# A change to a kernel

A Trainium2 kernel in raw Bass. Each change is traced through the code before it is run; then its result is given, and at the end why.

## The inputs

From the reference program:

~~~python
D_MODEL = 1024
BATCH = 1
SEQ = 1024
DEPTH = 1
CHUNK = 64
N_MIXERS = 3
N_HEADS = 16
HEAD_DIM = D_MODEL // N_HEADS
Q_BLOCK = 128
SG_CHUNK = 128
SG_WIDTH = D_MODEL
SG_GROUPS = 8
SG_GROUP_DIM = SG_WIDTH // SG_GROUPS
CONV_WIDTH = 31
D_FF = 4 * D_MODEL
N_A = (DEPTH + 2) // N_MIXERS
N_B = (DEPTH + 1) // N_MIXERS
N_C = DEPTH // N_MIXERS
EPS = 1e-6
D_MIX = D_MODEL
D_POOL = D_MIX // 4
POOL_WINDOWS = (2, 4, 8, 16)
N_POOL_GROUPS = len(POOL_WINDOWS)
POOL_GROUP = D_POOL // N_POOL_GROUPS
D_RWKV = D_MIX - D_POOL
HEAD_SIZE = 64
N_RWKV_HEADS = D_RWKV // HEAD_SIZE
D_DECAY_LORA = 64
D_AAA_LORA = 64
D_GATE_LORA = 128
D_RWKV_IN = 3 * D_RWKV + D_DECAY_LORA + D_AAA_LORA + D_GATE_LORA
D_IN = D_POOL + D_RWKV_IN
N_GROUPS = 4
EXPERTS_PER_GROUP = 8
N_EXPERTS = N_GROUPS * EXPERTS_PER_GROUP
TOP_K = 2
D_EXPERT = D_MODEL // 4
ROW_BLOCK = 128
LN_EPS = 1e-5
LNX_EPS = 64e-5
DEEPNORM_ALPHA = (2.0 * DEPTH) ** 0.25
DEEPNORM_BETA = (8.0 * DEPTH) ** -0.25
def setup_inputs(seed=0):
    out = dict(first_inputs(seed))
    for name, value in second_inputs(seed + 1).items():
        if name != "x":
            out[name + "_2"] = value
    return out
def setup_inputs(seed=0):
    import zlib
    import numpy as np
    out = dict(_drawn_inputs(seed))
    spreads = {}
    factors = {'norm_mix': 4.219,
     'fox_q_norm': 5.695,
     'fox_k_norm': 6.257,
     'a0_2': 4.622,
     'k_k_2': 23.644,
     'k_a_2': 3.193,
     'lnx_b_2': 28.92,
     'ln1_b_2': 3.768,
     'router_group_b_2': 4.998,
     'router_expert_b_2': 7.635,
     'ln2_b_2': 5.52,
     'w_up_2': 4.148,
     'lnx_g_2': 3.401}
    for name, (base, spread) in spreads.items():
        noise = np.random.default_rng([zlib.crc32(name.encode()), seed]).standard_normal(out[name].shape)
        drawn = base * np.exp(spread * noise) if base else spread * noise
        out[name] = __import__('jax').numpy.asarray(drawn.astype(out[name].dtype))
    for name, factor in factors.items():
        out[name] = (out[name] * factor).astype(out[name].dtype)
    return out
~~~

## The kernel

This version passes the check below. Parts that the changes do not touch are left out, as marked.

~~~python
from contextlib import ExitStack
import concourse.bass as bass
from concourse import mybir
F32 = mybir.dt.float32
BF16 = mybir.dt.bfloat16
I32 = mybir.dt.int32
U32 = mybir.dt.uint32
ALU = mybir.AluOpType
ACT = mybir.ActivationFunctionType
AX = mybir.AxisListType
P = 128
S = 1024
D = 1024
# ... lines 14 to 16 left out
HEADS = 16
# ... lines 18 to 30 left out
    def sb(self, name, shape, dt=F32):
        return self.stack.enter_context(self.nc.sbuf_tensor(f"{self.tag}_{name}", shape, dt))
    def ps(self, name, shape, dt=F32):
        return self.stack.enter_context(self.nc.psum_tensor(f"{self.tag}_{name}", shape, dt))
    def sem(self, name):
        handle = self.stack.enter_context(self.nc.semaphore(f"{self.tag}_{name}"))
        USED.append(handle)
        return handle
# ... lines 39 to 52 left out
def constants(nc, scope):
# ... lines 54 to 58 left out
    with Scope(nc, "cst") as c, nc.Block() as block:
        cleared = c.sem("cleared")
# ... lines 61 to 80 left out
        last = nc.tensor.matmul(pmod[:, m:m + 1], lhsT=acc[m // KT][:, (m % KT) * P:(m % KT + 1) * P],
                                rhs=ones[:, 0:1], start=True, stop=True)
# ... lines 83 to 86 left out
def first_columns_of_modulation(nc, dve, bank, cols, modc, finished):
    shift, scale = turned_rows(bank)
    bias, norm = KT, 7 * KT
# ... lines 90 to 97 left out
def modulation_columns(nc, dve, pmod, cols, n, modc, finished):
    bias, norm = KT + 3 * n * KT, KT + (6 + n) * KT
# ... lines 100 to 106 left out
def stage_norm_qkv(nc, x, cols1, w_ada, w_f, b_f, w_qkv, qk_gain, main, xres, modc, cols, silu, hT, wf, fb, ss, f_rows, gates, norm, gain, ident):
# ... lines 108 to 118 left out
    BLOCKS_OF = {"c11": (0, 0), "c22": (1, 1), "c21": (1, 0), "c12": (0, 1)}
    SQUARES = ("c11", "c22", "c21", "c12")
    with Scope(nc, "qkv") as s:
# ... lines 122 to 124 left out
        ps = s.ps("ps", [P, 8, NB])
# ... lines 126 to 167 left out
        with nc.Block() as block:
# ... lines 169 to 188 left out
            def _(pe):
                def product(c, i, name):
# ... lines 191 to 197 left out
                    t1, t2 = i * P, NB + i * P
# ... lines 199 to 214 left out
                def turn(r):
# ... lines 216 to 280 left out
            def _(act):
                def squares(c, i, name):
# ... lines 283 to 286 left out
                    t2, n2 = BLOCKS_OF[name]
# ... lines 288 to 329 left out
                for k in ON_ACT:
                    nc.scalar.activation(hT[:, k, :], hT[:, k, :], ACT.Identity, scale=modc[:, 0, 0, k:k + 1],
                                         bias=modc[:, 0, 1, k:k + 1]).then_inc(shifted_a, 1)
# ... lines 333 to 349 left out
            def _(dve):
# ... lines 351 to 370 left out
                def block_of(c, i, name):
                    t2, n2 = BLOCKS_OF[name]
# ... lines 373 to 377 left out
                def reduce_squares(c, i, name):
                    t2, n2 = BLOCKS_OF[name]
# ... lines 380 to 522 left out
        self.at = {}
    def add(self, *key):
        self.at[key] = len(self.at)
# ... lines 526 to 549 left out
def stage_attention(nc, x, xres, qkv, norm, gain, tail, f_rows, w_ada, w_o, silu, ada_acc, ident, ident16, future16):
    first = attention_turns()
    with Scope(nc, "att") as s:
# ... lines 553 to 560 left out
        wa = s.sb("wa", [P, 2, D])
        score = s.ps("score", [P, 4, NB])
        turn = s.ps("turn", [P, 2, NB])
# ... lines 564 to 578 left out
        with nc.Block() as block:
# ... lines 580 to 755 left out
            def _(act):
# ... lines 757 to 775 left out
                def exps(g, h):
# ... lines 777 to 779 left out
                    nc.scalar.activation(logits[g % 2][:, h, 0:(i + 1) * P], logits[g % 2][:, h, 0:(i + 1) * P], ACT.Exp,
                                         scale=-1.0, bias=nmax[:, g % 4, h, last:last + 1],
# ... lines 782 to 803 left out
            def _(pool):
                def stage(p):
                    for w in range(2):
                        heads = slice(w * HEADS + 2 * p, w * HEADS + 2 * p + 2)
# ... lines 808 to 825 left out
def finish_pass(nc, dve, C, gate, xres, t1, ended, base, copied):
# ... lines 827 to 832 left out
    def row(c, t, n, from_step):
        cs = slice(n * NB, (n + 1) * NB)
        dve.wait_ge(ended, from_step)
        scaled = step(nc.vector.tensor_tensor(c, c, gate[:, cs], ALU.mult))
# ... lines 837 to 866 left out
def stage_out_mlp(nc, main, tail, early, w1, w2, w_head, xres, ada_acc, b_ada, cols, modc, gates, ones, ident):
# ... lines 868 to 872 left out
    with Scope(nc, "mlp") as s:
# ... lines 874 to 878 left out
        ps = s.ps("ps", [P, 8, NB])
# ... lines 880 to 918 left out
        up, down, taken, part, squared = s.sem("up"), s.sem("down"), s.sem("taken"), s.sem("part"), s.sem("squared")
# ... lines 920 to 974 left out
        with nc.Block() as block:
# ... lines 976 to 1018 left out
            def _(pe):
# ... lines 1020 to 1024 left out
                def out_product(q, name):
# ... lines 1026 to 1028 left out
                    t1, t2 = 2 * q, 2 * q + 1
# ... lines 1030 to 1033 left out
                    rows, cols_of = {"m1": (main[:, t1, 0:NB], WO11), "m2": (main[:, t1, NB:D], WO21), "m5": (OS1, OT1),
# ... lines 1035 to 1102 left out
                def down_product(g, j, name):
                    t1, t2 = ((2 * (g % 2) + e) * P for e in range(2))
# ... lines 1105 to 1108 left out
                    T, S = down_sum[j % 2][0:3], down_sum[j % 2][3]
# ... lines 1110 to 1174 left out
            def _(act):
# ... lines 1176 to 1192 left out
                def take_h(half, c):
                    act.wait_ge(turned, half * KT + c + 1)
                    b = turn_bank(c) if half else 4 + c % 4
                    nc.scalar.activation(hT[:, c, half * NB:(half + 1) * NB], ps[:, b, :], ACT.Identity,
                                         scale=modc[:, 1, 0, c:c + 1], bias=modc[:, 1, 1, c:c + 1]).then_inc(h_taken, 1)
# ... lines 1198 to 1240 left out
            def _(dve):
                def sums_of(n):
                    A11, A12, A21, A22 = (w1s[:, n % 2, k0:k0 + HK, f * P:(f + 1) * P]
                                          for f, k0 in ((0, 0), (0, HK), (1, 0), (1, HK)))
                    S = [sums[n % 2][:, i, :].rearrange("p (k f) -> p k f", k=HK) for i in range(4)]
# ... lines 1246 to 1271 left out
                def add(n, name, out, product, other):
                    dve.wait_ge(up, up_at(n, product))
# ... lines 1274 to 1296 left out
                def down_sums(g, j, i, x):
                    at = FPAIRS * g + j
                    T, S = down_sum[j % 2][0:3], down_sum[j % 2][3]
# ... lines 1300 to 1309 left out
                    else:
                        dve.wait_ge(up, 7 * FPAIRS * (g // 2 + 1))
# ... lines 1312 to 1317 left out
                    else:
                        t1, t2 = ((2 * (g % 2) + e) * P for e in range(2))
# ... lines 1320 to 1450 left out
PAIRS = 6
HS = 64
NPAR = 10
MU_R, MU_K, MU_V, W0, A0, K_K, K_A, R_K, LNX_G, LNX_B = range(NPAR)
WIN = 64
WPAIRS = S // P // 2
LEVELS = 6
# ... lines 1458 to 1461 left out
class Steps:
    def __init__(self, sem, names):
        self.sem, self.names = sem, names.split()
    def at(self, i, name):
        return i * len(self.names) + self.names.index(name) + 1
class Early:
    def __init__(self, scope, par_all):
        self.par_all = par_all
        self.ws = scope.sb("ws", [P, 3, KT, P])
        self.up = scope.sb("up", [P, 3, P])
        self.gains = scope.sb("gains", [P, PAIRS * P])
        self.cst = scope.sb("cst", [P, 4 + LEVELS + 1, WIN])
        self.head_of = scope.sb("head_of", [P, 2])
        self.keep = scope.sb("keep", [P, 2 * P])
def stage_pool(nc, main, tail, early, head_cols, pool_w, inv_count, lora_in, gate, xres, y_dram, ident, pre, A):
# ... lines 1477 to 1479 left out
    with Scope(nc, "pool") as s:
# ... lines 1481 to 1484 left out
        ps = s.ps("ps", [P, 8, NB])
# ... lines 1486 to 1493 left out
        mm, copied, cleared, ended = s.sem("mm"), s.sem("copied"), s.sem("cleared"), s.sem("ended")
# ... lines 1495 to 1498 left out
        with nc.Block() as block:
            @block.sync
            def _(sp):
                sp.dma_start(hc[:], head_cols).then_inc(c_in, 16)
                sp.dma_start(pw[:], pool_w).then_inc(c_in, 16)
                sp.dma_start(ic[:], inv_count).then_inc(c_in, 16)
                sp.dma_start(pre.par_all[:], A["unit_cols"]).then_inc(pre_in, 16)
                sp.dma_start(pre.up[:], A["lora_up"][0]).then_inc(pre_in, 16)
# ... lines 1507 to 1509 left out
                sp.dma_start(pre.head_of[:], A["head_consts"]).then_inc(pre_in, 16)
# ... lines 1511 to 1553 left out
            def _(act):
                def take(half, n):
                    act.wait_ge(mm, place(half, n) + 1)
                    nc.scalar.copy(z[:, n, PAD + half * NB:PAD + (half + 1) * NB], ps[:, place(half, n), :]).then_inc(copied, 1)
                def scale_pooled(half, n):
                    i = 2 * half + POOLED.index(n)
                    act.wait_ge(pooled, i + 1)
                    nc.scalar.activation(mixed[:, n, half * NB:(half + 1) * NB], ps[:, i, :], ACT.Identity,
                                         scale=hc[:, 2 + n:3 + n]).then_inc(scaled, 1)
                for n in GROUP_ORDER:
                    take(0, n)
                for c in range(KT):
                    act.wait_ge(x_turned, c + 1)
                    nc.scalar.copy(xT[:, c, 0:NB], ps[:, 4 + c % 4, :]).then_inc(x_taken, 1)
# ... lines 1568 to 1570 left out
                nc.scalar.activation(lora_in[:, 1, :], lora_in[:, 1, :], ACT.Sigmoid).then_inc(bent, 1)
                act.wait_ge(lora, 4)
                nc.scalar.activation(lora_in[0:HS, 0, :], lora_in[0:HS, 0, :], ACT.Tanh).then_inc(bent, 1)
# ... lines 1574 to 1582 left out
            def _(dve):
# ... lines 1584 to 1618 left out
                nc.vector.memset(z[:, :, 0:PAD], 0.0).then_inc(cleared, 1)
                nc.vector.memset(acc[:, :, 0:PAD], 0.0).then_inc(cleared, 1)
                dve.wait_ge(ended, 15)
                dve.wait_ge(cleared, 2)
# ... lines 1623 to 1630 left out
def stage_rwkv(nc, ps, main, tail, early, pre, w_rkv, lora_up, ln_rows, lora_in, w_mix, ident):
    UT = 2 * P
    UNITS = PAIRS * WPAIRS
    NW = UT // WIN
    HALVES = P // WIN
    MID = WIN // 2 - 1
    TOP = LEVELS - 1
# ... lines 1638 to 1646 stand in the diff
        Z = s.sb("Z", [P, 3, UT + 1])
        rkv = s.sb("rkv", [P, 3, UT])
        R, K, V = (rkv[:, n, :] for n in range(3))
        T0, LW, L, LM, SA, AG, RK, KK, SQ, EP, EN, EX = (
            early[:, n * UT:(n + 1) * UT] for n in range(12))
        ends = s.sb("ends", [P, NW + 1])
# ... lines 1653 to 1659 stand in the diff
        KB = s.sb("KB", [P, 2, 2, P])
        tm = s.sb("tm", [P, 2, 3, P])
        GM = tail[:, 1536:2560].rearrange("p (h w n c) -> p h w n c", h=2, w=2, n=4)
        TI = tail[:, 0:256].rearrange("p (u c) -> p u c", u=4)
        TX = tail[:, 256:512].rearrange("p (u c) -> p u c", u=4)
# ... lines 1665 to 1675 left out
        mv = s.sb("mv", [P, 4, 2])
        rstd = s.sb("rstd", [P, 3, 4])
        def mixed(u):
            n = min(u, UNITS - 1)
            return mixT[:, 2 + n // WPAIRS, n % WPAIRS * UT:(n % WPAIRS + 1) * UT]
# ... lines 1681 to 1697 stand in the diff
        pe_y = Steps(s.sem("pe_norm"), "back")
        act_y = Steps(s.sem("act_norm"), "y_root n0 n1 n2 n3")
        dve_y = Steps(s.sem("dve_norm"), "s0 s1 s2 s3 a0 a1 a2 a3 y_eps y_inv y_nb y_out")
        pool_y = Steps(s.sem("pool_norm"), "y_g y_bv")
        pool_a = Steps(s.sem("pool_make"), "rk")
        def units():
            return [(2 * h + w, w, h) for h in range(2) for w in range(2)]
        def rows(e):
            return slice(e * WIN, (e + 1) * WIN)
        def heads(h):
            return slice(h * HS, (h + 1) * HS)
# ... lines 1709 to 1714 left out
        def wait(eng, steps, unit, name):
            if not (isinstance(unit, int) and unit < 0):
                eng.wait_ge(steps.sem, steps.at(unit, name))
        def each_unit(eng, body, around_last=None):
            for q in range(-1, UNITS + 1):
                last = q % WPAIRS == WPAIRS - 1
                nxt = q + 1 < UNITS
# ... lines 1722 to 1726 left out
        with nc.Block() as block:
            @block.sync
            def _(sp):
                for n in range(2):
                    sp.dma_start(main[:, :, D + n * NB:D + (n + 1) * NB], w_mix[n]).then_inc(mix_in, 16)
                for p in range(1, PAIRS):
                    for n in (1, 0, 2):
                        sp.wait_ge(pe_a.sem, pe_a.at((p - 1) * WPAIRS + WPAIRS - 1, "rkv"[n]))
                        sp.dma_start(ws[:, n, :, :], w_rkv[p][:, n, :, :]).then_inc(w_in[n], 16)
                        if n == 0:
                            sp.wait_ge(pe_a.sem, pe_a.at((p - 1) * WPAIRS + WPAIRS - 1, "g"))
                            sp.dma_start(up[:], lora_up[p]).then_inc(up_in, 16)
                sp.wait_ge(mix_in, 32)
                sp.wait_ge(pe_a.sem, pe_a.at(UNITS - 1, "g"))
                for n in range(2):
                    sp.dma_start(lora_in[:, n, :], ln_rows[n].partition_broadcast(P)).then_inc(rows_in, 16)
                sp.wait_ge(rows_in, 32)
            @block.tensor
            def _(pe):
                A_BANK, B_BANK = 6, 7
                def body(q, col, new_pair, prev, win, nxt):
# ... lines 1748 to 1760 stand in the diff
                        for k in range(KT):
                            last = nc.tensor.matmul(ps[:, B_BANK, 0:UT], lhsT=ws[:, 1, k, :], rhs=columns(k, slice(0, P)),
                                                    start=(k == 0), stop=(k == KT - 1))
                        last.then_inc(pe_a.sem, 1)
                    def project(n, halves):
# ... lines 1766 to 1768 left out
                        if 0 in halves:
                            if new_pair:
                                pe.wait_ge(w_in[n], 16 * new_pair)
                            if n == 0:
                                wait(pe, act_a, u, "a")
                            else:
                                wait(pe, act_a, u, "g")
                                if win:
# ... lines 1777 to 1782 stand in the diff
                        if 2 * KT - 1 in halves:
                            last.then_inc(pe_a.sem, 1)
                    def gram(w):
                        for n in range(2):
                            at = (2 * w + n) * 2 * WIN
                            for i, h, e in quarters(w):
                                last = nc.tensor.matmul(ps[rows(e), 2 + h, at:at + 2 * WIN].rearrange("p (a b) -> p a b", a=2),
                                                        lhsT=KB[heads(h), w, 1 - n, rows(e)],
                                                        rhs=AR[heads(h), u % 2, :, w * P + e * WIN:w * P + (e + 1) * WIN],
                                                        start=True, stop=True)
# ... lines 1793 to 1803 stand in the diff
                                                     V[:, w * P:(w + 1) * P])):
                                last = nc.tensor.transpose(ps[:, w, n * P:(n + 1) * P], src, ident[:])
# ... lines 1806 to 1813 stand in the diff
                        wait(pe, act_w, y, "y1")
                        nc.tensor.matmul(ps[:, B_BANK, UT:2 * UT], lhsT=up[:, 2, :], rhs=lora_in[:, 1, bass.ds(col, UT)],
                                         start=True, stop=True).then_inc(pe_a.sem, 1)
                        project_keys()
                    if win:
                        wait(pe, act_w, q, "b3")
                        wait(pe, dve_w, q, "gk")
                        for i, w, h, e, to in crossed():
# ... lines 1822 to 1838 stand in the diff
                            project(2, range(0, 1))
                        if l == 4:
                            project(2, range(4, 8))
                        if l == 5:
                            if prev:
                                if nxt:
                                    wait(pe, dve_a, u, "n2")
                                elif win:
                                    wait(pe, dve_w, q, "bon")
# ... lines 1848 to 1862 left out
                    for l in range(1, LEVELS):
                        if win:
                            wait(pe, dve_w, q, f"ti{l - 1}")
# ... lines 1866 to 1868 left out
                            last.then_inc(pe_w.sem, 1)
                        between(l)
                        if win:
                            wait(pe, act_w, q, f"x{l}")
                            if l == 1:
                                wait(pe, act_w, q, "tx_1")
                            else:
                                wait(pe, dve_w, q, f"tx{l - 1}")
                            if l == TOP and nxt:
                                wait(pe, dve_a, u, "r_z")
# ... lines 1879 to 1885 left out
                            last.then_inc(pe_w.sem, 1)
                        behind(l)
                    project(2, range(13, 16))
                    if not win:
                        if nxt:
                            wait(pe, dve_a, u, "R")
                            for w in range(2):
                                last = gram(w)
                            last.then_inc(pe_a.sem, 1)
                        return
                    wait(pe, dve_w, q, f"tx{TOP}")
                    wait(pe, act_w, q, "aw1")
                    if prev:
                        wait(pe, dve_y, y, "y_out")
                    elif nxt:
                        wait(pe, dve_a, u, "n2")
                    for tile in range(2):
# ... lines 1903 to 1906 left out
                        last.then_inc(pe_w.sem, 1)
# ... lines 1908 to 1929 left out
                    def e_state(n):
# ... lines 1931 to 1933 left out
                        last.then_inc(pe_w.sem, 1)
                    def y_state(n):
                        for h in range(2):
                            last = nc.tensor.matmul(y_out(h, n // HALVES, n % HALVES), lhsT=QT[heads(h), n, :], rhs=ST[heads(h), n, :],
                                                    start=False, stop=True)
                        return last
                    if nxt:
                        wait(pe, act_a, u, "v")
                    else:
                        wait(pe, act_w, y, "y1")
                    y_from_v(0)
                    wait(pe, act_w, q, "gh0")
                    e_from_v(0)
                    wait(pe, act_w, q, "gh1")
                    for w in range(2):
                        for i, h, e in quarters(w):
# ... lines 1950 to 1956 stand in the diff
                            last = nc.tensor.matmul(ps[heads(h), e, w * HS:(w + 1) * HS], lhsT=GH[rows(e), i, 0, :],
                                                    rhs=tm[rows(e), w, 0, heads(h)], start=True, stop=True)
                    last.then_inc(pe_w.sem, 1)
                    y_from_h(0)
                    e_from_h(0).then_inc(pe_w.sem, 1)
                    wait(pe, act_w, q, "z")
# ... lines 1963 to 1985 stand in the diff
                        gram(1).then_inc(pe_a.sem, 1)
# ... lines 1987 to 1993 stand in the diff
                        wait(pe, act_w, UNITS - 1, "y1")
                        wait(pe, dve_w, UNITS - 1, "st3")
                        wait(pe, dve_y, (PAIRS - 1) * WPAIRS, "y_out")
# ... lines 1997 to 2003 stand in the diff
            def _(act):
                def body(q, col, new_pair, prev, win, nxt):
                    u, y = q + 1, q - 1
                    def make(*args, **kw):
                        if nxt:
                            nc.scalar.activation(*args, **kw).then_inc(act_a.sem, 1)
                    def copy(steps, dst, src):
                        nc.scalar.copy(dst, src).then_inc(steps.sem, 1)
                    def bank(b):
                        return ps[:, b, 0:UT]
                    def x_out(l):
                        if win:
                            wait(act, pe_w, q, f"x{l}")
                            if l == 1:
# ... lines 2018 to 2029 stand in the diff
                            copy(act_w, AW[rows(1 - e), 2:4, 0, :], ps[rows(e), 0:2, HS:P])
                        for w in range(2):
                            for h in range(2):
                                nc.scalar.activation(tm[:, w, 0, heads(h)], ps[:, w, P + h * HS:P + (h + 1) * HS], ACT.Identity,
                                                     scale=n2[:, w, h:h + 1]).then_inc(act_w.sem, 1)
                        wait(act, dve_w, q, "tx0")
                        for e in range(2):
                            copy(act_w, TX[rows(1 - e), 2:4, :], XS[rows(e), 2:4, :])
                    if nxt:
                        wait(act, pe_a, u, "k")
                        copy(act_a, Z[:, 1, 1:], bank(7))
                        copy(act_a, mixed(u), ps[:, 7, UT:2 * UT])
                    if win:
                        wait(act, pe_w, q, "ak_v")
# ... lines 2044 to 2046 left out
                    if nxt:
                        wait(act, dve_a, u, "kk")
# ... lines 2049 to 2059 left out
                    if nxt:
                        wait(act, pe_a, u, "r")
                        copy(act_a, Z[:, 0, 1:], bank(6))
                    if prev:
                        wait(act, dve_y, y, "y_nb")
                        for n in range(4):
                            nc.scalar.activation(YN[:, n // 2, n % 2, :], Y[:, n // 2, n % 2, :], ACT.Identity,
                                                 scale=rstd[:, 1, n:n + 1], bias=rstd[:, 2, n:n + 1]).then_inc(act_y.sem, 1)
                    x_out(4)
                    x_out(5)
                    if nxt:
                        wait(act, pe_a, u, "v")
                        copy(act_a, Z[:, 2, 1:], bank(7))
                    if win:
                        for w in range(2):
                            wait(act, pe_w, q, f"gh{w}")
                            copy(act_w, GH[:].rearrange("p (h w) a d -> p h w (a d)", w=2)[:, :, w, :],
                                 ps[:, 4 - 2 * w:6 - 2 * w, 0:P])
                        wait(act, pe_w, q, "z")
                        copy(act_w, ZT[:].rearrange("p (w e) d -> p w e d", e=HALVES),
                             ps[:, 0:HALVES, 0:2 * HS].rearrange("p e (w d) -> p w e d", w=2))
# ... lines 2081 to 2086 stand in the diff
                def body(q, col, new_pair, prev, win, nxt):
                    u, y = q + 1, q - 1
                    tt = nc.gpsimd.tensor_tensor
                    if prev:
                        gain = gains[:, (y // WPAIRS) * P:(y // WPAIRS + 1) * P].unsqueeze(1).to_broadcast([P, 2, P])
# ... lines 2092 to 2094 left out
                        wait(pool, pool_w, y, "bv")
# ... lines 2096 to 2098 left out
                    if win:
                        wait(pool, dve_w, q, "bon")
                        wait(pool, act_w, q, "b3")
                        tt(BV[:], tm[:, :, 2, :].rearrange("p w (h d) -> p w h d", h=2),
                           bon[:].unsqueeze(3).to_broadcast([P, 2, 2, HS]), ALU.mult).then_inc(pool_w.sem, 1)
                    if nxt:
                        wait(pool, dve_a, u, "r")
                        tt(RK[:], R, K, ALU.mult).then_inc(pool_a.sem, 1)
                each_unit(pool, body)
            @block.vector
            def _(dve):
                tt, ts, stt = nc.vector.tensor_tensor, nc.vector.tensor_scalar, nc.vector.scalar_tensor_tensor
                copy, rec, put = nc.vector.tensor_copy, nc.vector.reciprocal, nc.vector.copy_predicated
                block_of = [m.bitcast(U32).unsqueeze(1).unsqueeze(1).to_broadcast([P, 2, 2, WIN]) for m in level]
                def by_head(a):
                    return a[:].rearrange("p (h w) t -> p h w t", h=2)
                def windows(a):
# ... lines 2116 to 2123 stand in the diff
                        if nxt:
                            if need:
                                wait(dve, dve_a, u, need)
                            ins_of(*args, **kw).then_inc(dve_a.sem, 1)
                    def norm(need, ins_of, *args, **kw):
# ... lines 2129 to 2132 left out
                    def window(need, ins_of, *args, **kw):
                        if win:
                            if need:
                                wait(dve, dve_w, q, need)
                            ins_of(*args, **kw).then_inc(dve_w.sem, 1)
                    def get(steps, unit, name, exists):
                        if exists:
                            wait(dve, steps, unit, name)
                    def t_in(l):
                        if l < TOP:
                            get(pe_w, q, f"t{l}", win)
                            window(None, put, by_head(TI), block_of[l],
                                   ps[:, 2:4, 0:2 * WIN].rearrange("p h (w t) -> p h w t", w=2))
                            window(f"ti{l}", nc.vector.transpose, tail[:, 256:384], tail[:, 0:128])
                            for e in range(2):
                                window(None, nc.vector.transpose, tail[rows(1 - e), 384:512], tail[rows(e), 128:256])
                        else:
# ... lines 2150 to 2159 stand in the diff
                    for w in range(2):
                        for h in range(2):
                            window(None, stt, out=GM[:, h, w, 0:2, :].rearrange("p a b -> p (a b)"),
                                   in0=ps[:, 2 + h, 4 * w * WIN:(4 * w + 2) * WIN],
                                   scalar=n2[:, w, h:h + 1], in1=causal[:, 0:2 * WIN], op0=ALU.mult, op1=ALU.mult)
# ... lines 2165 to 2172 left out
                    window("tx0_0", nc.vector.transpose, tail[:, 0:128], tail[:, 256:384])
                    window("tx0", nc.vector.transpose, tail[:, 128:256], tail[:, 640:768])
                    get(act_w, y, "y1", prev)
                    for n in range(4):
                        norm(None, nc.vector.bn_stats, stats[:, n, :], Y[:, n // 2, n % 2, :])
# ... lines 2178 to 2186 stand in the diff
                    make("scan", tt, windows(LM), windows(L), windows(L)[:, :, MID:MID + 1].to_broadcast([P, NW, WIN]), ALU.subtract)
                    make("lm", tt, EX[:], LM[:], LW[:], ALU.subtract)
                    make("lm", copy, ends[:, 1:NW + 1], windows(LM)[:, :, WIN - 1])
                    make("ends", tt, fac_log[:], ends[:, 0:NW], windows(L)[:, :, MID], ALU.add)
                    make("fac", copy, ends[:, 0:1], ends[:, NW:NW + 1])
                    if new_pair is not None:
                        wait(dve, dve_a, u - 1, "carry")
                        nc.vector.memset(Z[:, :, 0:1], 0.0).then_inc(zeroed, 1)
# ... lines 2195 to 2210 stand in the diff
                    norm("y_inv", stt, out=rstd[:, 2, :], in0=mv[:, :, 0], scalar=-1.0, in1=rstd[:, 1, :], op0=ALU.mult, op1=ALU.mult)
                    t_in(3)
# ... lines 2213 to 2220 stand in the diff
                        wait(dve, act_a, y, "g")
                        wait(dve, pe_y, y, "back")
                        norm(None, stt, out=gate_then_out, in0=ps[:, 5, 0:UT], scalar=par_all[:, y * NPAR + LNX_B:y * NPAR + LNX_B + 1],
                             in1=gate_then_out, op0=ALU.add, op1=ALU.mult)
                    t_in(5)
# ... lines 2226 to 2229 left out
                    make("k_a", tt, KB[:, :, 0, :], K.rearrange("p (w t) -> p w t", w=2), tiles(EN), ALU.mult)
# ... lines 2231 to 2255 left out
                    else:
                        window("st2", ts, STF[:], ST[:, NW - 1, :], fac_exp[:, 0:1], None, ALU.mult)
                        get(pe_w, q, "e3", win)
                        window("stf3", stt, out=ST[:, 0, :], in0=ps[:, HALVES - 1, 0:HS], scalar=fac_exp[:, 0:1], in1=STF[:],
                               op0=ALU.mult, op1=ALU.add)
                    get(act_a, u, "fac", nxt)
# ... lines 2262 to 2268 stand in the diff
    for c in range(2):
        done(nc.vector.bn_stats(stats[:, c, :], src[:, c * NB:(c + 1) * NB]))
    done(nc.vector.bn_aggr(mv[:, 0:2], stats[:].rearrange("p a b -> p (a b)")))
    nc.vector.tensor_scalar(mv[:, 2:3], mv[:, 1:2], LN_EPS, None, ALU.add).then_inc(root_ready, 1)
    dve.wait_ge(rooted, n + 1)
# ... lines 2274 to 2303 left out
def stage_mix_route(nc, ps, mixT, ws, rows, hres, h_dram, w_router, b_router, counts_in, tok_of_row, routing, w_gu, w_d, gu, dn,
# ... lines 2305 to 2309 left out
    with Scope(nc, "mixr") as s:
# ... lines 2311 to 2335 left out
        with nc.Block() as block:
# ... lines 2337 to 2350 left out
            def _(pe):
# ... lines 2352 to 2356 left out
                def turn(t):
# ... lines 2358 to 2437 left out
            def _(dve):
                step = [0]
                tt, ts, stt, red, ttr = (nc.vector.tensor_tensor, nc.vector.tensor_scalar, nc.vector.scalar_tensor_tensor,
# ... lines 2441 to 2478 left out
                def find_slot(t):
# ... lines 2480 to 2493 left out
                    for c in range(2):
                        ts(slot[:, c, t % 2, :], iota_p, pos[:, c, t:t + 1], None, ALU.is_equal).then_inc(slotted_half, 1)
# ... lines 2496 to 2519 left out
def stage_experts_combine(nc, h_dram, w_gu, w_d, gu, dn, xg, over, tok_of_row, routing, y_dram, room, rows, diag, hres, dest, wgt, ln_rows,
                          out_rows, ident):
    NW = 4
    RING = 4
    with Scope(nc, "ex") as s:
# ... lines 2525 to 2540 left out
        ps = s.ps("ps", [P, 2 * RING, NB])
        px, pg, ph, py = (ps[:, 2 * n:2 * n + 2, :] for n in range(4))
# ... lines 2543 to 2564 left out
        with nc.Block() as block:
            @block.sync
            def _(sp):
# ... lines 2568 to 2574 left out
                for n in range(2):
                    sp.dma_start(rows[:, n, :], ln_rows[n].partition_broadcast(P)).then_inc(r_in, 16)
# ... lines 2577 to 2654 left out
            def _(pe):
# ... lines 2656 to 2660 left out
                def up(ring, b, n):
# ... lines 2662 to 2808 left out
            def _(dve):
# ... lines 2810 to 2841 left out
                tt, ts, red, stt = (nc.vector.tensor_tensor, nc.vector.tensor_scalar, nc.vector.tensor_reduce,
# ... lines 2843 to 2941 left out
def first_program(nc, A, scope, xres, f_rows, consts):
# ... lines 2943 to 2956 left out
    tail = scope.sb("tail", [P, 7 * NB])
# ... lines 2958 to 2968 left out
            ps = x.ps("ps", [P, 8, NB])
# ... lines 2970 to 2988 left out
def layouts_second(np, I):
# ... lines 2990 to 3000 left out
    pool_w = np.zeros((P, 2, P), np.float32)
# ... lines 3002 to 3005 left out
    up = np.zeros((PAIRS, P, 3, P), np.float32)
# ... lines 3007 to 3020 left out
    heads = (a[:, None] // 64 == np.arange(2)[None, :]).astype(np.float32)
# ... lines 3022 to 3055 left out
def kernel(**inputs):
# ... lines 3057 to 3059 left out
    I = {k: np.asarray(v) for k, v in inputs.items()}
    L = {**layouts_first(np, I), **layouts_second(np, I), **layouts_third(np, I)}
    nc = _bacc.Bacc("TRN2", target_bir_lowering=False, num_devices=1)
    arrays, A = {}, {}
    for name, a in L.items():
        a = np.ascontiguousarray(a)
        arrays[f"in_{name}"] = a
        A[name] = nc.dram_tensor(f"in_{name}", a.shape, mybir.dt.from_np(a.dtype), kind="ExternalInput").ap()
    out = nc.dram_tensor("out_0", (1, S, D), F32, kind="ExternalOutput").ap()
    h_rows = nc.dram_tensor("h_rows", (S, D), F32, kind="Internal").ap()
    f_rows = nc.dram_tensor("f_rows", (HEADS, S), F32, kind="Internal").ap()
    y_rows = nc.dram_tensor("y_rows", (ROWS, D), F32, kind="Internal").ap()
    USED.clear()
    with Scope(nc, "all") as g:
        consts = constants(nc, g)
        xres = g.sb("xres", [P, TT, D])
        main, tail, early, gates, norm = first_program(nc, A, g, xres, f_rows, consts)
# ... lines 3077 to 3080 left out
~~~

## The check

Each version is built for the chip and then run in the instruction-level simulator with its race detector on. The run must end, and the outputs must be finite and agree with the reference within bounds. A version can fail by a data race, a semaphore race, a deadlock, NaN or inf, wrong values, a read of memory that it has not written, or a refusal by the build. The simulator fills memory that was never written with NaN and refuses most reads of bytes that still belong to an earlier tile.

## Change 1, to the kernel above

~~~diff
--- before.py
+++ after.py
@@ -1638,9 +1638,9 @@
     with Scope(nc, "rwkv") as s:
         ws, up, par_all, gains, cst, head_of, keep = pre.ws, pre.up, pre.par_all, pre.gains, pre.cst, pre.head_of, pre.keep
         xT, mixT = main[:, :, 2 * D:3 * D], main[:, :, 0:D]
-        par = s.sb("par", [P, NPAR])
-        half = s.sb("half", [P, 4])
-        one_ka = s.sb("one_ka", [P, 1])
+        halves = tail[:, 768:768 + UNITS * NPAR]
+        rest_ka = tail[:, 1024:1024 + UNITS * NPAR]
+        rk_all = tail[:, 1280:1280 + 2 * UNITS].rearrange("p (u h) -> p u h", h=2)
         causal = cst[:, 0:4, :].rearrange("p a b -> p (a b)")
         level = [cst[:, 4 + n, :] for n in range(LEVELS)]
         same_place = cst[:, 4 + LEVELS, :]
@@ -1653,7 +1653,6 @@
         fac_log = s.sb("fac_log", [P, NW])
         fac_exp = s.sb("fac_exp", [P, NW])
         fac_in = s.sb("fac_in", [P, NW - 1])
-        rk_of = s.sb("rk_of", [P, 2])
         n2 = s.sb("n2", [P, 2, 2])
         bon = s.sb("bon", [P, 2, 2])
         AR = early[:, 12 * UT:16 * UT].rearrange("p (a b c) -> p a b c", a=2, b=2)
@@ -1681,17 +1680,17 @@
         w_in = [s.sem("w_in_r"), s.sem("w_in_k"), s.sem("w_in_v")]
         mixed_first, rows_in = s.sem("mixed_first"), s.sem("rows_in")
         up_in, cleared, zeroed, mix_in = s.sem("up_in"), s.sem("cleared"), s.sem("zeroed"), s.sem("mix_in")
-        pe_l = Steps(s.sem("pe_lora"), "w a")
+        pe_l = Steps(s.sem("pe_lora"), "wa")
         pe_a = Steps(s.sem("pe_make"), "g k kk_sum r v gram")
         act_a = Steps(s.sem("act_make"), "w a k g kk_sq ep en ex fac r v")
-        dve_a = Steps(s.sem("dve_make"), "par half one_ka lw scan lm lx ends fac ends_on k_d k kk ag k_a rk_of sq_max n2 "
+        dve_a = Steps(s.sem("dve_make"), "lw scan lm lx ends fac ends_on k_d k kk ag k_a sq_max n2 "
                       "r_z r_d r sakk A B K v_z v_d v R carry fac_in")
-        pe_w = Steps(s.sem("pe_win"), "bonus turn ak_v " +
-                     " ".join(f"x{l} t{l}" for l in range(1, TOP)) + f" x{TOP} u{TOP} gh0 gh1 q z own0 "
+        pe_w = Steps(s.sem("pe_win"), "turn ak_v x1 t1 x2 bonus t2 " +
+                     " ".join(f"x{l} t{l}" for l in range(3, TOP)) + f" x{TOP} u{TOP} gh0 gh1 q z own0 "
                      "e0 own1 e1 y_half e2 own2 e3 y")
         act_w = Steps(s.sem("act_win"), "tmkv aw0 aw0_0 aw0_1 b0 b1 b2 b3 tx_0 tx_1 aw1 " + " ".join(f"x{l}" for l in range(1, LEVELS)) +
                       " gh0 gh1 z y0 y1")
-        dve_w = Steps(s.sem("dve_win"), "gb0 gb1 gb2 gb3 ab0 ab1 tx0_0 tx0 gk ti0_0 ti0 bon ti1 tx1_0 tx1_1 tx1 ti2 tx2_0 tx2_1 tx2 "
+        dve_w = Steps(s.sem("dve_win"), "gb0 gb1 gb2 gb3 ab0 ab1 tx0_0 tx0 gk ti0_0 ti0 ti1 tx1_0 tx1_1 tx1 ti2 tx2_0 tx2_1 tx2 bon "
                       "ti3 tx3_0 tx3_1 tx3 ti4 tx4_0 tx4_1 tx4 tx5 "
                       "stf0 q st0 stf1 st1 stf2 st2 stf3 st3")
         pool_w = Steps(s.sem("pool_win"), "bv")
@@ -1748,13 +1747,15 @@
                     u, y = q + 1, q - 1
                     def columns(k, part):
                         return xT[part, k, (col + NB) % S:(col + NB) % S + UT]
-                    def decay_and_rate(unit, n):
+                    def decay_and_rate(unit):
                         if unit >= UNITS:
                             return
                         if unit and unit % WPAIRS == 0:
                             pe.wait_ge(up_in, 16 * (unit // WPAIRS))
-                        nc.tensor.matmul(ps[:, 4, n * UT:(n + 1) * UT], lhsT=up[:, n, :],
-                                         rhs=lora_in[:, 0, bass.ds(unit % WPAIRS * UT, UT)], start=True, stop=True).then_inc(pe_l.sem, 1)
+                        for n in range(2):
+                            last = nc.tensor.matmul(ps[:, 4 + n, 0:UT], lhsT=up[heads(n), n, :],
+                                                    rhs=lora_in[heads(n), 0, bass.ds(unit % WPAIRS * UT, UT)], start=True, stop=True)
+                        last.then_inc(pe_l.sem, 1)
                     def project_keys():
                         if new_pair:
                             pe.wait_ge(w_in[1], 16 * new_pair)
@@ -1777,6 +1778,8 @@
                                     wait(pe, act_w, q, "aw1")
                         for at in halves:
                             k, half = at // 2, at % 2
+                            if n and at == 1:
+                                wait(pe, dve_a, u, "n2")
                             for m in range(2):
                                 last = nc.tensor.matmul(ps[heads(m), banks[half], 0:UT], lhsT=ws[heads(half), n, k, heads(m)],
                                                         rhs=columns(k, heads(half)), start=(k == 0), stop=(k == KT - 1))
@@ -1793,11 +1796,6 @@
                         return last
                     if win:
                         wait(pe, dve_a, q, "R")
-                        wait(pe, pool_a, q, "rk")
-                        for w in range(2):
-                            last = nc.tensor.matmul(ps[:, 5, 2 * w:2 * w + 2], lhsT=RK[:, w * P:(w + 1) * P], rhs=rk_of[:],
-                                                    start=True, stop=True)
-                        last.then_inc(pe_w.sem, 1)
                         wait(pe, dve_w, y, "st3")
                         for w in range(2):
                             for n, src in enumerate((AR[:, q % 2, 0, w * P:(w + 1) * P], KB[:, w, 1, :], KB[:, w, 0, :],
@@ -1806,8 +1804,7 @@
                         last.then_inc(pe_w.sem, 1)
                     if nxt:
                         if u < 2:
-                            for n in range(2):
-                                decay_and_rate(u, n)
+                            decay_and_rate(u)
                         if new_pair:
                             pe.wait_ge(up_in, 16 * new_pair)
                         wait(pe, act_a, u - 1, "v")
@@ -1822,17 +1819,25 @@
                             last = nc.tensor.matmul(ps[rows(to), h, w * HS:(w + 1) * HS], lhsT=GM[rows(e), h, w, 2, :],
                                                     rhs=tm[rows(e), w, 2, heads(h)], start=True, stop=True)
                         last.then_inc(pe_w.sem, 1)
+                    def sums_by_head(at, rows_of, factor):
+                        for w in range(2):
+                            for h in range(2):
+                                for e in range(HALVES):
+                                    last = nc.tensor.matmul(ps[rows(e), h, at + w:at + w + 1],
+                                                            lhsT=rows_of[heads(h), w * P + e * WIN:w * P + (e + 1) * WIN],
+                                                            rhs=factor[heads(h), h:h + 1], start=True, stop=True)
+                        return last
                     def between(l):
                         if l == 1:
                             project(0, range(0, 4))
                         if l == 2:
+                            if win:
+                                wait(pe, act_w, q, "aw1")
+                                wait(pe, pool_a, q, "rk")
+                                sums_by_head(0, RK, rk_all[:, q, :]).then_inc(pe_w.sem, 1)
                             if nxt:
                                 wait(pe, act_a, u, "kk_sq")
-                                wait(pe, dve_w, q, "bon")
-                                for w in range(2):
-                                    last = nc.tensor.matmul(ps[:, 5, 2 * w:2 * w + 2], lhsT=SQ[:, w * P:(w + 1) * P], rhs=head_of[:],
-                                                            start=True, stop=True)
-                                last.then_inc(pe_a.sem, 1)
+                                sums_by_head(2, SQ, head_of).then_inc(pe_a.sem, 1)
                             project(0, range(7, 10))
                         if l == 3:
                             project(0, range(13, 16))
@@ -1950,7 +1955,9 @@
                             last = nc.tensor.matmul(ps[heads(h), 2 + e, w * WIN:(w + 1) * WIN], lhsT=GH[rows(e), i, 0, :],
                                                     rhs=GM[rows(e), h, w, 1, :], start=True, stop=True)
                     last.then_inc(pe_w.sem, 1)
+                    wait(pe, dve_w, q, "bon")
                     if nxt:
+                        wait(pe, dve_a, u, "n2")
                         wait(pe, dve_a, u, "v_z")
                     for w in range(2):
                         for i, h, e in quarters(w):
@@ -1963,23 +1970,23 @@
                     wait(pe, dve_w, y, "st3")
                     wait(pe, pe_w, q, "own0")
                     e_state(0)
-                    wait(pe, dve_w, q, "q")
-                    y_state(0)
                     e_from_v(1)
                     e_from_h(1).then_inc(pe_w.sem, 1)
                     wait(pe, dve_w, q, "st0")
                     e_state(1)
+                    wait(pe, dve_w, q, "q")
+                    y_state(0)
                     y_state(1).then_inc(pe_w.sem, 1)
-                    decay_and_rate(u + 1, 0)
+                    if nxt:
+                        wait(pe, dve_a, u, "R")
+                        gram(0)
                     wait(pe, dve_w, q, "st1")
                     wait(pe, pe_w, q, "own1")
                     e_state(2)
                     wait(pe, act_w, q, "y0")
                     y_from_v(1)
                     y_from_h(1).then_inc(pe_w.sem, 1)
-                    if nxt:
-                        wait(pe, dve_a, u, "R")
-                        gram(0)
+                    decay_and_rate(u + 1)
                     wait(pe, dve_w, q, "st2")
                     e_state(3)
                     if nxt:
@@ -1987,7 +1994,6 @@
                     wait(pe, pe_w, q, "own2")
                     y_state(2)
                     y_state(3).then_inc(pe_w.sem, 1)
-                    decay_and_rate(u + 1, 1)
                 def mix_first(n):
                     if n == 0:
                         pe.wait_ge(mix_in, 32)
@@ -1997,7 +2003,7 @@
                     for k in range(KT):
                         nc.tensor.matmul(ps[:, n, :], lhsT=mixT[:, k, 0:P], rhs=main[:, k, D + n * NB:D + (n + 1) * NB],
                                          start=(k == 0), stop=(k == KT - 1)).then_inc(mixed_first, 1)
-                pe.wait_ge(cleared, 2)
+                pe.wait_ge(cleared, 5)
                 each_unit(pe, body, mix_first)
                 pe.wait_ge(mixed_first, 2 * KT)
             @block.scalar
@@ -2018,12 +2024,13 @@
                                 wait(act, act_w, q, "tx_1")
                             copy(act_w, XS[:].rearrange("p (h w) t -> p h (w t)", h=2), ps[:, 2:4, 0:2 * WIN])
                     if nxt:
-                        wait(act, dve_a, u, "one_ka")
-                        wait(act, pe_l, u, "a")
-                        make(LW[:], ps[:, 4, 0:UT], ACT.Tanh, bias=half[:, 0:1], scale=0.5)
-                        make(SA[:], ps[:, 4, UT:2 * UT], ACT.Tanh, bias=half[:, 1:2], scale=0.5)
+                        wait(act, dve_a, u - 1, "fac_in")
+                        wait(act, pe_l, u, "wa")
+                        make(LW[:], ps[:, 4, 0:UT], ACT.Tanh, bias=halves[:, u * NPAR + W0:u * NPAR + W0 + 1], scale=0.5)
+                        make(SA[:], ps[:, 5, 0:UT], ACT.Tanh, bias=halves[:, u * NPAR + A0:u * NPAR + A0 + 1], scale=0.5)
                     if win:
                         wait(act, pe_w, q, "turn")
+                        wait(act, pool_w, y, "bv")
                         copy(act_w, tm[:, :, 1:3, :], ps[:, 0:2, 2 * P:4 * P].rearrange("p w (a b) -> p w a b", a=2))
                         copy(act_w, AW[:, 0:2, 0, :], ps[:, 0:2, 0:HS])
                         for e in range(2):
@@ -2081,6 +2088,7 @@
                         for w in range(2):
                             wait(act, pe_w, q, ("y_half", "y")[w])
                             copy(act_w, Y[:, w, :, :], ps[:, 6:8, 0:HS])
+                act.wait_ge(cleared, 5)
                 each_unit(act, body)
             @block.gpsimd
             def _(pool):
@@ -2116,8 +2124,6 @@
                     return a[:].rearrange("p (n t) -> p n t", n=NW)
                 def tiles(a):
                     return a[:].rearrange("p (w t) -> p w t", w=2)
-                def col_of(n):
-                    return par[:, n:n + 1]
                 def body(q, col, new_pair, prev, win, nxt):
                     u, y = q + 1, q - 1
                     def make(need, ins_of, *args, **kw):
@@ -2150,10 +2156,9 @@
                             get(pe_w, q, f"u{l}", win)
                             window(f"tx{l - 1}", put, by_head(TX), block_of[l],
                                    ps[:, 4, 0:4 * WIN].rearrange("p (h w t) -> p h w t", h=2, w=2))
-                    get(dve_a, u - 1, "fac_in", nxt)
-                    make(None, copy, par[:], par_all[:, u * NPAR:(u + 1) * NPAR] if nxt else None)
-                    make("par", ts, half[:], par[:, W0:K_A + 1], 0.5, None, ALU.mult)
-                    make("par", ts, one_ka[:], col_of(K_A), -0.5, 1.0, ALU.mult, ALU.add)
+                    def col_of(n, table=par_all):
+                        at = min(u, UNITS - 1) * NPAR + n
+                        return table[:, at:at + 1]
                     get(pe_a, q, "gram", win)
                     if win:
                         wait(dve, dve_a, q, "n2")
@@ -2178,9 +2183,6 @@
                     for n in range(4):
                         norm("s3" if n == 0 else None, nc.vector.bn_aggr, mv[:, n, :], stats[:, n, :])
                     norm("a3", ts, rstd[:, 0, :], mv[:, :, 1], LNX_EPS, None, ALU.add)
-                    get(pe_w, q, "bonus", win)
-                    get(pool_w, y, "bv", win and prev)
-                    window(None, copy, bon[:].rearrange("p w h -> p (w h)"), ps[:, 5, 0:4])
                     get(act_a, u, "a", nxt)
                     make(None, ts, LW[:], LW[:], 0.5 * DECAY, 0.5 * DECAY, ALU.mult, ALU.add)
                     make("lw", nc.vector.tensor_tensor_scan, L[:], keep[:], LW[:], 0.0, ALU.mult, ALU.add)
@@ -2195,16 +2197,19 @@
                         dve.wait_ge(zeroed, new_pair + 1)
                     get(act_a, u, "k", nxt)
                     make(None, tt, T0[:], Z[:, 1, 0:UT], Z[:, 1, 1:], ALU.subtract)
+                    get(pool_a, q, "rk", win and nxt)
                     make("k_d", stt, out=K, in0=T0[:], scalar=col_of(MU_K), in1=Z[:, 1, 1:], op0=ALU.mult, op1=ALU.add)
                     make("k", ts, KK[:], K, col_of(K_K), None, ALU.mult)
                     t_in(1)
-                    make("one_ka", ts, AG[:], SA[:], half[:, 3:4], one_ka[:], ALU.mult, ALU.add)
+                    make(None, ts, AG[:], SA[:], col_of(K_A, halves), col_of(K_A, rest_ka), ALU.mult, ALU.add)
                     make("ag", tt, K, K, AG[:], ALU.mult)
-                    make("par", ts, rk_of[:], head_of[:], col_of(R_K), None, ALU.mult)
                     t_in(2)
+                    get(pe_w, q, "bonus", win)
+                    get(pool_w, y, "bv", win and prev)
+                    window(None, copy, bon[:].rearrange("p w h -> p h w"), ps[:, 0:2, 0:2])
                     get(pe_a, u, "kk_sum", nxt)
                     get(act_w, q, "b3", win and nxt)
-                    make(None, ts, n2[:].rearrange("p w h -> p (w h)"), ps[:, 5, 0:4], 2.0, 2e-24, ALU.mult, ALU.max)
+                    make(None, ts, n2[:].rearrange("p w h -> p h w"), ps[:, 0:2, 2:4], 2.0, 2e-24, ALU.mult, ALU.max)
                     make("sq_max", rec, n2[:].rearrange("p w h -> p (w h)"), n2[:].rearrange("p w h -> p (w h)"))
                     get(act_y, y, "y_root", prev)
                     norm(None, rec, rstd[:, 1, :], rstd[:, 1, :])
@@ -2213,8 +2218,8 @@
                     get(act_a, u, "r", nxt)
                     make(None, tt, Z[:, 0, 1:], ps[:, 4, 0:UT], Z[:, 0, 1:], ALU.add)
                     make("r_z", tt, T0[:], Z[:, 0, 0:UT], Z[:, 0, 1:], ALU.subtract)
+                    t_in(4)
                     make("r_d", stt, out=R, in0=T0[:], scalar=col_of(MU_R), in1=Z[:, 0, 1:], op0=ALU.mult, op1=ALU.add)
-                    t_in(4)
                     make("ag", stt, out=SA[:], in0=SA[:], scalar=1.0, in1=KK[:], op0=ALU.add, op1=ALU.mult)
                     if prev:
                         gate_then_out = mixed(y)
@@ -2262,7 +2267,12 @@
                     make(None, copy, fac_in[:], fac_exp[:, 1:NW])
                 nc.vector.memset(ends[:], 0.0).then_inc(cleared, 1)
                 nc.vector.memset(ST[:], 0.0).then_inc(cleared, 1)
-                dve.wait_ge(cleared, 2)
+                ts(halves, par_all[:], 0.5, None, ALU.mult).then_inc(cleared, 1)
+                ts(rest_ka, par_all[:], -0.5, 1.0, ALU.mult, ALU.add).then_inc(cleared, 1)
+                tt(rk_all, head_of[:].unsqueeze(1).to_broadcast([P, UNITS, 2]),
+                   par_all[:].rearrange("p (u n) -> p u n", n=NPAR)[:, :, R_K:R_K + 1].to_broadcast([P, UNITS, 2]),
+                   ALU.mult).then_inc(cleared, 1)
+                dve.wait_ge(cleared, 5)
                 each_unit(dve, body)
                 dve.wait_ge(dve_y.sem, dve_y.at(UNITS - 1, "y_out"))
 def layer_norm_steps(nc, dve, src, stats, mv, g_row, b_row, n, done, root_ready, rooted):
~~~

### Trace

1. The hunks, in order.
   - 1638, 1653: `par`, `half`, `one_ka`, `rk_of` go. `halves`, `rest_ka`, `rk_all` become views of `tail`.
   - 1681: step names of `pe_l`, `dve_a`, `pe_w`, `dve_w`.
   - 1748: `decay_and_rate` writes banks 4 and 5, one row half each.
   - 1777: a wait on `n2` before the second half of `project(2)`.
   - 1793, 1822: the bonus moves from bank 5 to banks 0 and 1, inside `between(2)`. `kk_sum` moves there too.
   - 1950 to 1987: waits before `z`; `y_state(0)`, `gram(0)` and `decay_and_rate` move.
   - 1997, 2081, 2262: `cleared` reaches 5.
   - 2018: ACT waits on `fac_in` and on pool `bv`, and reads bank 5.
   - 2116 to 2213: the DVE order and its table lookups.

2. Tables. `WPAIRS` = 1024/128/2 = 4 and `UNITS` = 24, so `UNITS * NPAR` = 240. The columns are 768..1007, 1024..1263 and 1280..1327 of a 3584-column `tail`. The printed users are TI 0..255, TX 256..511, a transpose source at 640..767, and GM 1536..2559. None overlaps. The definitions at 1665 to 1675 are left out, so another view of `tail` there cannot be excluded or asserted.

3. Table values. Old `half` columns 0, 1 and 3 were W0, A0 and K_A times 0.5; `halves[u*10+W0]`, `[A0]` and `col_of(K_A, halves)` give the same. `rest_ka` is 1 - 0.5*K_A, as `one_ka` was. `rk_all[:, u, h]` is `head_of[:, h]` times R_K of unit u. DVE writes them with three increments after two memsets: total 5. PE, ACT and DVE each wait for 5 before their bodies. Pool reads none of them. `col_of` clamps u = 24 to 23, where `make` issues nothing.

4. `dve_a` count. The makes in order: LW lw, L scan, LM lm, EX lx, ends, fac, ends_on, T0 k_d, K k, KK kk, AG ag, K k_a, sq_max, n2, Z r_z, T0 r_d, R r, SA sakk. Three makes left the start and one left `rk_of`; four names left the list. The counts agree.

5. `dve_w` and `pe_w` counts. `t_in(2)` gives ti2 tx2_0 tx2_1 tx2, then bon, then ti3. The PE loop gives x2, then `between(2)` with bonus, then t2. The tail gives z own0 e0 own1 e1 y_half e2 own2 e3 y: `e_from_h(1)` own1, `e_state(1)` e1, `y_state(1)` y_half. The move of `y_state(0)` carries no increment. All match.

6. `pe_l` has one step per unit. Body q=-1 issues unit 0. Body q=0 issues 1 and, later, 2. Body q=1 issues 3. At q=22, unit 24 returns early. ACT waits u+1, in order.

7. Do the two decay matmuls give the old result? Each now contracts 64 rows: rows 0:64 for n=0, 64:128 for n=1. The tanh acts on `lora_in[0:HS, 0, :]`, so the decay rows are the lower ones. The filling of `up` is left out; it starts as zeros, which fits a half per output. Two row tiles may not write one bank and quadrant at once; these use banks 4 and 5.

8. Banks 4 and 5 at `decay_and_rate(u + 1)`, middle trip q=5. Bank 4 holds r's second half, read at r_z; PE waits `r_z` at TOP. The u5 result is read at tx5, also waited. Bank 5 holds `back`, read at y_out, also waited. GH w=0 in both banks is read by ACT, and PE waits gh0. Then the rate for unit 7 stays until ACT in body 6 copies it. PE in body 6 writes bank 4 only after `wait(pe, act_a, u, "a")`, and `back` comes at l=5, later. At q=0, unit 1 is written after `wait(pe, dve_a, q, "R")`, which is past r_z and past ACT's reads for unit 0. Closed for the uses named here.

9. Bonus shape. Output `ps[rows(e), h, at + w]` takes `RK[heads(h), w*128+e*64 ...]`: K=64, M=64, N=1. Row tile h goes only to bank h. Token w, e, t lands on partition e*64+t, and the `p h w` view puts it in `bon[:, w, h]`. `kk_sum` uses columns 2:4 and the `p h w` view of `n2`. Right values.

10. What lies in banks 0 and 1 at l=2? The turned tiles and ak_v; ACT's last read is aw1, and PE waits aw1. Each of the new groups is a single start/stop matmul, so clearing the bank's bits harms no open sum: r accumulates in other banks.

11. The removed `wait(pe, dve_w, q, "bon")`: can PE write columns 2:4 of banks 0 and 1 while DVE copies columns 0:2? That would collide by bank and quadrant, as the Trainium skill's PSUM page says, whatever the columns. DVE issues `t_in(2)` before the copy, and `t_in` does `get(pe_w, q, "t2", win)`. PE issues t2 after both sets of sums, and matmuls complete in program order. So the copy starts after them. Closed.

12. After that, who overwrites banks 0 and 1? The `aw1` wait in `project` and the `v_z` wait before z suggest v's second half uses one of them; the `banks` line is left out. The new `n2` wait at `at == 1` follows both DVE reads. z waits on bon and n2. For q=23 only bon is needed. n2 needs kk_sum, b3 and t2. Would `at == 1` precede t2? The only printed early call is `range(0, 1)`; the next slice is left out.

13. Overwritten sources. K of u against pool's RK of q: `get(pool_a, q, "rk", win and nxt)` precedes it. RK of u: pool waits DVE `r` of u, issued after bon of q, hence after the bonus matmuls. tm against pool's BV of y: ACT waits `bv` of y. Pool `bv` of y needs bon and b3 of y, both earlier, so there is no cycle.

14. The removed DVE wait on `fac_in` of u-1. ACT now waits for it before making LW and SA, and DVE waits `act_a` u "a" before its first make. Own-engine reads of `ends` and Z are therefore ordered through ACT. The GM windows still wait n2 and gram.

15. `gram(0)` moves ahead of `e_state(2)`. It writes banks 2 and 3, columns 0:256, whose QT data is read at "q"; PE waited "q", and gh1 before. It needs `R` of u. A cycle exists only if DVE makes R after waiting for e2. Those DVE lines, 2231 to 2255, are left out. The old order proves R comes before the e3 wait, not before e2. This stays open, with no printed line against it.

16. `e_state(1)` now comes before the "q" wait, but needs st0, which follows q in the DVE names. `y_state(0)` and `y_state(1)` still follow `y_from_h(0)` in banks 6 and 7.

17. Weighing: no fault is proved. The riskiest new access is the bonus copy beside the `kk_sum` writes in banks 0 and 1, closed by `get(pe_w, q, "t2", win)`. The open places include hidden views of `tail` and R's place before e2. A pass is forecast.

Verdict before the run: it passes the check (chance of passing: 75 in 100).

### Result

The version passed the check. It also gave the right result on a Trainium2 chip.

## Why change 1 passed

A near version failed with a data race:

~~~text
RaceCondition: Single-core race (core 0)
WRITE(rwkv_tm) without proper synchronization with prior op READ(rwkv_tm) which is Pool instruction #50, but this WRITE is only synchronized with Pool instructions through #49.
Prior Instruction I-22738 :  PL TensorTensor wait:S[rwkv_act_win]>=8 out=[dt.float32@rwkv_BV_set:[[256, 128], [1, 256]]] in=[dt.float32@rwkv_tm_set+256:[[768, 128], [384, 2], [1, 128]], dt.float32@rwkv_bon_set:[[4, 128], [1, 4], [0, 64]]] op=AluOpType.mult  update:S[rwkv_pool_win]++1
[cut]
~~~

From that version to this one:

~~~diff
--- before.py
+++ after.py
@@ -2031,4 +2031,5 @@
                     if win:
                         wait(act, pe_w, q, "turn")
+                        wait(act, pool_w, y, "bv")
                         copy(act_w, tm[:, :, 1:3, :], ps[:, 0:2, 2 * P:4 * P].rearrange("p w (a b) -> p w a b", a=2))
                         copy(act_w, AW[:, 0:2, 0, :], ps[:, 0:2, 0:HS])
~~~

The easiest place to break is `tm`. Pool's BV product reads `tm[:, :, 2, :]`, and in the next body ACT overwrites `tm[:, :, 1:3, :]`.

In the old kernel no direct wait ordered these. In body y Pool issues the BV product for y and then RK for q. PE waited `wait(pe, pool_a, q, "rk")` before the bonus and turn matmuls, and ACT waits for "turn". So BV of y had finished before ACT's copy. This change moves the rk wait into `between(2)`, behind the turn, and the chain is lost. The added `wait(act, pool_w, y, "bv")` restores it.

The near version differs only by that line. Its message names the Pool read at `rwkv_tm_set+256`, which is slot 2, with `rwkv_act_win>=8`. The eighth ACT name is b3, so this is the BV product of unit 0. The message gives the write only as WRITE(rwkv_tm); it is likely ACT's copy for unit 1, the printed write that covers slot 2. Sync reached only Pool #49, one short of #50. DVE's own `get(pool_w, y, "bv", win and prev)` comes later in its body and orders only the `bon` copy.

The rule comes from the message and the code: a write over a read by another engine needs a wait that covers that read.

The trace in hindsight. The forecast was right. Step 13 decided it: "tm against pool's BV of y: ACT waits `bv` of y" names the pair that the near version races on, and it shows that there is no cycle. It does not say which protection the rk move took away, and step 17 ranks the bonus copy as riskier. Step 11 closes that copy soundly through t2.

Recounted: 240 columns per table, 48 for `rk_all`, four makes and four names removed, `cleared` 5, gram(0) columns 0:256.

Steps 2, 7, 12 and 15 rested in part on left-out lines. The passing result settles their doubts in the simulator: no hidden view of `tail` clashes, and R does not wait for e2. The chip run gave the right result as well.

To carry over. When a semaphore wait is moved later on one engine, list every buffer that it ordered indirectly through later signals, including earlier instructions of the engine waited for, and check that each overwrite still has a wait covering the old read.
